# Two modulated transformer layers: differential attention, FFN, gated linear attention, expert routing

A Trainium2 kernel in raw Bass, and a series of changes to it. Each change is traced through the code, then its result is given.

The kernel runs two layers over 256 tokens of width 1024, held feature-first in `xT`: differential attention with a gated FFN, then chunked gated linear attention with a routed mixture of experts. The sync engine streams weight blocks through a ring of six slots, guarded by `landed` semaphores and by counts that tell when a slot has been used. The tensor engine writes projections in turn into PSUM banks 0 to 3 (`psum[f % 4]`) and uses banks 4 to 7 for most sums and states. The activation engine evacuates banks and computes squares, roots and exponentials, while the vector engine does normalisation, gating and residuals. Every hand-over is an explicit semaphore count: `s_fill` and `s_evac` number the projection fills, `s_root` numbers the roots through the offsets in `ROOT`, and `link` orders dependent instructions on one engine.

## The inputs

The reference program's inputs, by name, type and shape:

~~~text
x: float32 [1, 256, 1024]
c: float32 [1, 1024]
ada_w: float32 [2, 1024, 6144]
ada_b: float32 [2, 6144]
norm1_g: float32 [2, 1024]
norm2_g: float32 [2, 1024]
da_w_in: float32 [1, 1024, 3072]
da_q_gain: float32 [1, 2, 64]
da_k_gain: float32 [1, 2, 64]
da_lam_q1: float32 [1, 64]
da_lam_k1: float32 [1, 64]
da_lam_q2: float32 [1, 64]
da_lam_k2: float32 [1, 64]
da_subln_g: float32 [1, 128]
da_w_out: float32 [1, 1024, 1024]
gla_w_in: float32 [1, 1024, 3072]
gla_w_a1: float32 [1, 1024, 16]
gla_w_a2: float32 [1, 16, 512]
gla_b_a: float32 [1, 512]
gla_out_g: float32 [1, 256]
gla_w_out: float32 [1, 1024, 1024]
ffn_w1: float32 [1, 1024, 2816]
ffn_w3: float32 [1, 1024, 2816]
ffn_w2: float32 [1, 2816, 1024]
moe_router: float32 [1, 1024, 8]
moe_w1: float32 [1, 8, 1024, 3584]
moe_w3: float32 [1, 8, 1024, 3584]
moe_w2: float32 [1, 8, 3584, 1024]
~~~

## The kernel

This version passes the check below. Parts that the changes do not touch are left out, as marked.

~~~python
import math
from contextlib import ExitStack
import concourse.bass as bass
from concourse import mybir
ALU = mybir.AluOpType
ACT = mybir.ActivationFunctionType
AX_X = mybir.AxisListType.X
F32 = mybir.dt.float32
F32R = mybir.dt.float32r
I32 = mybir.dt.int32
P = 128
D = 1024
S = 256
TT = S // P
KT = D // P
CHUNK = 64
EPS = 1e-6
H = 8
DH = 64
LAMBDA_INIT = 0.8 - 0.6 * math.exp(-0.3 * 0)
GH = 4
DV = D // GH
NC = S // CHUNK
GLA_RANK = 16
GLA_TAU = 16.0
FFN = 2816
FT = FFN // P
NE = 8
EF = 3584
FW = 512
FPC = FW // P
ECW = [1024, 1024, 1024, 512]
ECH = len(ECW)
EHALF = EF // FW
NCH = (FFN + FW - 1) // FW
HIDDEN = -1e30
SLOTS = 6
SLOT = KT * FW
SUB = 1024
PPC = SLOT // SUB
PIECES = 5
OVER = 3
AHEAD = PIECES - 1
# ... lines 44 to 59 left out
def parts_of(c):
    return ECW[c] // FW
def stream_of_expert():
    order = []
    for c in range(ECH):
        order += [(what, c, part) for what in ("w1", "w3") for part in range(parts_of(c))]
        if c:
            order += [("w2", c - 1, part) for part in range(parts_of(c - 1))]
    return order + [("w2", ECH - 1, part) for part in range(parts_of(ECH - 1))]
def build(nc, t):
    order = stream_before_experts()
    index = {key: i for i, key in enumerate(order)}
    PRE = len(order)
    eorder = stream_of_expert()
    PER = len(eorder)
    EQ = PER * PPC
# ... lines 76 to 83 left out
    FQ = len(fpieces)
# ... lines 85 to 87 left out
    TURN_AT = {g_last["w3", c] + 2: c for c in range(ECH)}
    SPREAD_AT = 5
    PT_AT = g_last["w3", 0] + 5
    GAIN_AT = g_last["w3", 1] + 5
    GATHER_AT = g_last["w3", ECH - 1] + 5
    proj_rank = {k: i + 1 for i, k in enumerate([k for k in order if k[0][:-1] in ("in", "out")])}
    ada_rank = {k: i + 1 for i, k in enumerate([k for k in order if k[0].startswith("ada")])}
    ROOT = {"norm0": 0, "qk": 1, "sub": 9, "norm1": 13, "norm2": 14, "gla": 15, "norm3": 19}
    with ExitStack() as ctx:
        def sb(name, shape, dt=F32):
            return ctx.enter_context(nc.sbuf_tensor(name, shape, dt))
        def sem(name):
            return ctx.enter_context(nc.semaphore(name))
        with ExitStack() as of_mixers:
            def sb_mixer(name, shape):
                return of_mixers.enter_context(nc.sbuf_tensor(name, shape, F32))
            V = sb_mixer("V", [P, TT, D])
# ... lines 105 to 123 left out
        NPAR = 8 + 16 + 16 + 96 + 5
# ... lines 125 to 145 left out
        with ExitStack() as of_trunk:
            xT = of_trunk.enter_context(nc.sbuf_tensor("xT", [P, KT, S], F32))
            sq = of_trunk.enter_context(nc.sbuf_tensor("sq", [P, KT, S], F32))
        h_lo = sb("h_lo", [P, TT, D], F32R)
        h_hi = sb("h_hi", [P, TT, D], F32R)
        SUB_BANKS = (6, 0, 1, 2)
        psum = [ctx.enter_context(nc.psum_tensor(f"bank{i}", [P, 512], F32)) for i in range(8)]
        s_small = sem("s_small")
        s_late = sem("s_late")
        landed = [sem(f"landed{i}") for i in range(SLOTS)]
        s_ada = sem("s_ada")
        ada_used = sem("ada_used")
        s_const = sem("s_const")
        s_constv = sem("s_constv")
        s_tp = sem("s_tp")
        s_par = sem("s_par")
        s_cact = sem("s_cact")
        s_xt = sem("s_xt")
        s_x = sem("s_x")
        s_modp = sem("s_modp")
        s_mod = sem("s_mod")
        s_sq = sem("s_sq")
        s_ssq = sem("s_ssq")
        s_root = sem("s_root")
        s_hp = sem("s_hp")
        s_h = sem("s_h")
        s_fill = sem("s_fill")
# ... lines 173 to 208 left out
        s_kv = sem("s_kv")
        s_st = sem("s_st")
        s_go = sem("s_go")
        s_goe = sem("s_goe")
        s_gss = sem("s_gss")
        s_gn = sem("s_gn")
        s_lg = sem("s_lg")
        s_sel = sem("s_sel")
        s_pos = sem("s_pos")
        s_ht = sem("s_ht")
        s_hth = sem("s_hth")
        s_htl = sem("s_htl")
        s_dg = sem("s_dg")
# ... lines 222 to 254 left out
        s_chain = sem("s_chain")
        s_achain = sem("s_achain")
        s_gchain = sem("s_gchain")
        dist_i = sq[:, 0, :].bitcast(I32)
        slot_i = sq[:, 1, :].bitcast(I32)
        row_a, row_b = sq[:, 2, 0:P], sq[:, 3, 0:P]
        lam_in = sq[:, 4, :].rearrange("p (j d) -> p j d", j=4)
        lam_pr = sq[:, 5, 0:2 * DH].rearrange("p (j d) -> p j d", j=2)
        ba_row = work[:, 0, 1280:1792]
        wa1 = work[:, 0, 1792:1920].rearrange("p (k n) -> p k n", k=KT)
        wa2 = work[0:GLA_RANK, 1, 1536:2048]
        x_rows = work[:, :, 0:D]
        def att(h):
            w = work[:, h % 2, :]
            return {"t1": w[:, 0:512].rearrange("p (m s) -> p m s", m=2),
                    "t0": w[:, 512:768].rearrange("p (m s) -> p m s", m=2),
                    "d1": w[:, 768:1024], "d0": w[:, 1024:1152], "pt": w[:, 1152:1536]}
# ... lines 272 to 297 left out
        def slot(i, n=SLOT):
            return ring[:, i % SLOTS, 0:n]
        def chunk_in(w, c0, n):
            return w[:, c0:c0 + n].rearrange("(k p) n -> p k n", p=P)
        def ffn_width(f):
            return min(FW, FFN - f * FW)
# ... lines 304 to 319 left out
        def slot_view(i, k, n):
            return ring[:, i % SLOTS, 0:k * n].rearrange("p (k n) -> p k n", k=k)
# ... lines 322 to 333 left out
        def raw_tile(q):
            kind, f, j = fpieces[q]
            if kind == "w2":
                return slot_view(index[kind, f], ffn_width(f) // P, D)[:, j:j + 1, :]
            return slot_view(index[kind, f], KT, ffn_width(f))[:, :, j * P:(j + 1) * P]
        def split_tile(w, q):
            k = 1 if fpieces[q][0] == "w2" else KT
            return w[:, q % PIECES, :].rearrange("p (k n) -> p k n", k=k)
        def ring_slot(m, i):
            return PRE + m * PER + i
        def raw_piece(m, q):
            i, p = divmod(q, PPC)
            return ring[:, ring_slot(m, i) % SLOTS, p * SUB:(p + 1) * SUB]
        def piece_no(m, q):
            return FQ + m * EQ + q
        def wait_landed(eng, i):
            eng.wait_ge(landed[i % SLOTS], 16 * (i // SLOTS + 1))
        block = ctx.enter_context(nc.Block())
        @block.sync
        def _(sp):
# ... lines 354 to 358 left out
            for j, name in enumerate(("da_lam_q1", "da_lam_k1", "da_lam_q2", "da_lam_k2")):
                sp.dma_start(lam_in[:, j, :], t[name][0:1, :].to_broadcast([P, DH])).then_inc(s_small, 16)
            def wait_used(key):
                kind, f = key
                if kind.startswith("ada"):
                    sp.wait_ge(ada_used, ada_rank[key])
                elif kind in ("w1", "w3", "w2"):
                    sp.wait_ge(lo_done, fpiece[kind, f, ffn_width(f) // P - 1] + 1)
                else:
                    sp.wait_ge(s_fill, 2 * proj_rank[key])
            def load(i, key):
                if i >= SLOTS:
                    wait_used(order[i - SLOTS])
                src, k, n = source(key)
                sp.dma_start(slot_view(i, k, n), src).then_inc(landed[i % SLOTS], 16)
            for i, key in enumerate(order):
                load(i, key)
                if key == ("w1", 1):
                    sp.wait_ge(s_o, H)
                    sp.dma_start(ba_row[:, :], t["gla_b_a"][0:1, :].to_broadcast([P, 512])).then_inc(s_late, 16)
                    sp.dma_start(wa1[:, :, :], t["gla_w_a1"][0].rearrange("(k p) n -> p k n", p=P)).then_inc(s_late, 16)
                    sp.dma_start(wa2[:, :], t["gla_w_a2"][0]).then_inc(s_late, 16)
                    sp.dma_start(router[:, :, :], t["moe_router"][0].rearrange("(k p) n -> p k n", p=P)).then_inc(s_late, 16)
            for m in range(NE):
                for i in range(PER):
# ... lines 384 to 388 left out
                    src, k, n = expert_source(m, i)
                    sp.dma_start(slot_view(at, k, n), src).then_inc(landed[at % SLOTS], 16)
            sp.wait_ge(s_fin, 1)
            for tt in range(TT):
# ... lines 393 to 395 left out
        def _(pool):
            n = [0]
            def link(ins):
                n[0] += 1
                ins.then_inc(s_gchain, 1)
                pool.wait_ge(s_gchain, n[0])
            nc.gpsimd.memset(ident[:], 0.0).then_inc(s_gchain, 1)
            nc.gpsimd.memset(ones[:], 1.0).then_inc(s_gchain, 1)
            nc.gpsimd.memset(halves[:], 0.0).then_inc(s_gchain, 1)
            n[0] = 3
# ... lines 406 to 416 left out
            last.then_inc(s_const, 1)
            pool.wait_ge(s_gn, 8)
            link(nc.gpsimd.memset(lower_e, 1.0))
            nc.gpsimd.affine_select(out=before, in_=ones[:], compare_op=ALU.is_gt, fill=0.0, base=0,
# ... lines 421 to 424 left out
            for m in range(1, NE):
                for n in range(4):
                    tt, half = divmod(n, 2)
                    dst = x_acc[:, tt, half * 512:(half + 1) * 512]
                    pool.wait_ge(s_scb, 4 * (m - 1) + n + 1)
                    nc.gpsimd.tensor_tensor(dst, dst, scattered[:, n % 2, :], ALU.add).then_inc(s_add, 1)
        @block.tensor
        def _(pe):
# ... lines 433 to 453 left out
            def norm_sums(n, tiles=range(KT)):
                for k in tiles:
                    pe.wait_ge(s_sq, 8 * n + k + 1)
                    last = mm(psum[6][:, 0:S], ones[:], sq[:, k, :], start=(k == 0), stop=(k == KT - 1))
                if k == KT - 1:
                    last.then_inc(s_ssq, 1)
            def half_project(key, ready, token_major, g):
                i = index[key]
                w = slot_view(i, KT, FW)
                wait_landed(pe, i)
                src, signal, base = ready
                f = fill[0]
                if f >= 4:
                    pe.wait_ge(s_evac, f - 3)
                if token_major:
                    for k in range(KT):
                        pe.wait_ge(signal, base + k + 1)
                        last = mm(psum[f % 4][:, :], src[:, k, g * P:(g + 1) * P], w[:, k, :],
                                  start=(k == 0), stop=(k == KT - 1))
                else:
                    for j in range(2):
                        for k in range(KT):
                            pe.wait_ge(signal, base + k + 1)
                            m = 2 * g + j
                            last = mm(psum[f % 4][:, j * S:(j + 1) * S], w[:, k, m * P:(m + 1) * P], src[:, k, :],
                                      start=(k == 0), stop=(k == KT - 1))
                last.then_inc(s_fill, 1)
                fill[0] += 1
            def project(key, ready, token_major):
                for g in range(2):
                    half_project(key, ready, token_major, g)
            def qk_sums(f):
                pe.wait_ge(s_qsq, f + 1)
                if f >= 2:
                    pe.wait_ge(s_root, ROOT["qk"] + f - 1)
                mm(psum[4 + f % 2][:, :], halves[:], sq[:, 2 * (f % 4):2 * (f % 4) + 2, :],
                   start=True, stop=True).then_inc(s_qss, 1)
            norm_sums(0)
            pe.wait_ge(s_par, 1)
            pe.wait_ge(s_root, ROOT["norm0"] + 1)
            turn_third(0, 0)
            turn_third(0, 1)
# ... lines 496 to 520 left out
            def attend(h):
# ... lines 522 to 526 left out
                mm(psum[5][:, P:S], V[:, 1, h * P:(h + 1) * P], a["pt"][:, S:S + P], start=False,
                   stop=True).then_inc(s_o, 1)
            def head_sums(g):
                pe.wait_ge(s_oe, 2 * g + 2)
                mm(psum[SUB_BANKS[g]][:, :], ones[:], sq[:, 2 * g:2 * g + 2, :], start=True, stop=True).then_inc(s_oss, 1)
            pe.wait_ge(s_qn, 8)
            pe.wait_ge(s_evac, 12)
            scores(0)
            scores(1)
# ... lines 536 to 540 left out
                if h == H - 2:
                    pe.wait_ge(s_mx, H)
                    for g in range(3):
                        head_sums(g)
            head_sums(3)
            pe.sem_inc(w_free, PIECES)
            project(("out0", 0), (oT, s_on, 0), False)
            half_project(("out0", 1), (oT, s_on, 0), False, 0)
            norm_sums(1, range(0, 2))
            half_project(("out0", 1), (oT, s_on, 0), False, 1)
            norm_sums(1, range(2, KT))
            pe.wait_ge(s_evac, 16)
            def hidden(what, f, j):
                q = fpiece[what, f, j]
# ... lines 555 to 606 left out
            for tt in range(TT):
                mm(psum[4 + tt][:, :], a1T[:, tt * P:(tt + 1) * P], wa2[:, :], start=True,
                   stop=True).then_inc(s_z, 1)
            project(("in1", 1), h2, False)
            pe.wait_ge(s_la, 1)
# ... lines 612 to 633 left out
            last.then_inc(s_am, 1)
            def chunk_state(c):
                r0, tt = (c % 2) * CHUNK, c // 2
                if c:
                    pe.wait_ge(s_st, c)
                else:
                    pe.wait_ge(s_ame, 1)
                for g in range(GH):
                    last = mm(psum[4 + g // 2][:, (g % 2) * DV:(g % 2 + 1) * DV], kdt[r0:r0 + CHUNK, g * TT + tt, :],
                              V[r0:r0 + CHUNK, tt, g * DV:(g + 1) * DV], start=True, stop=True)
                last.then_inc(s_kv, 1)
            project(("in1", 4), h2, False)
            pe.wait_ge(s_evac, 24)
            chunk_state(0)
            half_project(("in1", 5), h2, False, 0)
            chunk_state(1)
            half_project(("in1", 5), h2, False, 1)
            chunk_state(2)
            def head_out_sums(g):
                pe.wait_ge(s_goe, g + 1)
                if g == 2:
                    pe.wait_ge(s_mod, 12)
                for v in range(2):
                    last = mm(psum[4 + g][:, 0:S], ones[:], rstd[:, 2 * g + v, :],
                              start=(v == 0), stop=(v == 1))
                last.then_inc(s_gss, 1)
            for g in range(GH):
                pe.wait_ge(s_evac, 25 + g)
                for v in range(2):
                    for tt in range(TT):
                        o = v * S + tt * P
                        mm(psum[g][:, o:o + P], V[:, tt, g * DV + v * P:g * DV + (v + 1) * P], am[:, g * TT + tt, :],
                           start=(v == 0 and tt == 0), stop=False, skip_group_check=True)
                if g == 0:
                    pe.wait_ge(s_st, NC - 1)
                for v in range(2):
                    for c in range(1, NC):
                        o = v * S + c * CHUNK
                        last = mm(psum[g][:, o:o + CHUNK], state[c - 1][:, g, v * P:(v + 1) * P],
                                  qd[:, g, c * CHUNK:(c + 1) * CHUNK], start=False, stop=True, skip_group_check=True)
                last.then_inc(s_go, 1)
                if g:
                    head_out_sums(g - 1)
            head_out_sums(GH - 1)
            project(("out1", 0), (oT, s_gn, 0), False)
            half_project(("out1", 1), (oT, s_gn, 0), False, 0)
            norm_sums(3, range(0, 2))
            half_project(("out1", 1), (oT, s_gn, 0), False, 1)
            norm_sums(3, range(2, KT))
            for tt in range(TT):
# ... lines 684 to 687 left out
            last.then_inc(s_lg, 1)
            pe.wait_ge(s_evac, 32)
            def tokens_first(n, src, bank, done):
                tt, half = divmod(n, 2)
                for k in range(4):
                    last = nc.tensor.transpose(psum[bank][:, k * P:(k + 1) * P],
                                               src[:, half * 4 + k, tt * P:(tt + 1) * P], ident[:])
                last.then_inc(done, 1)
# ... lines 696 to 707 left out
            mm(psum[7][:, 2 * NE:3 * NE], ones[:], selT[:, 0, :], start=True, stop=False)
            mm(psum[7][:, 2 * NE:3 * NE], ones[:], selT[:, 1, :], start=False, stop=True).then_inc(s_pos, 1)
            def gather(m):
                pe.wait_ge(s_P, m + 1)
# ... lines 712 to 719 left out
            def spread(m):
                pe.wait_ge(s_eye, m)
                for n in range(4):
                    tt, half = divmod(n, 2)
                    to, own = PmT[:, tt * P:(tt + 1) * P], slice(half * 512, (half + 1) * 512)
                    mm(psum[2 + n][:, :], to, hg_1[0][:, (m - 1) % 2, own], start=True, stop=False)
                    mm(psum[2 + n][:, :], to, hg_1[1][:, (m - 1) % 2, own], start=False, stop=True).then_inc(s_sct, 1)
            def slots_turned(m):
                pe.wait_ge(s_gs, m + 1)
# ... lines 729 to 734 left out
            def expert(m):
                for q in range(EQ):
                    i, p = divmod(q, PPC)
                    what, c, part = eorder[i]
                    Q = piece_no(m, q)
# ... lines 740 to 819 left out
        def _(act):
            A = nc.scalar.activation
            n_link = [0]
            def link(ins):
                n_link[0] += 1
                ins.then_inc(s_achain, 1)
                act.wait_ge(s_achain, n_link[0])
            def rows(dst, r0, src, n):
                act.dma_start(dst[r0:r0 + n, :], src).then_inc(s_small, 16)
            rows(row_a, 0, t["c"].rearrange("o (k p) -> (o k) p", p=P), 8)
            rows(row_a, 8, t["norm1_g"].rearrange("l (k p) -> (l k) p", p=P), 16)
# ... lines 831 to 835 left out
            act.wait_ge(s_lam, 1)
            A(lam[:, 2:4], lam[:, 0:2], ACT.Exp).then_inc(s_lame, 1)
            def squares(n):
                if n == 0:
                    act.wait_ge(s_constv, 1)
                for k in range(KT):
                    act.wait_ge(s_x, 8 * n + k + 1)
                    A(sq[:, k, :], xT[:, k, :], ACT.Square).then_inc(s_sq, 1)
            tiles_done = [0]
            def split_up_to(q_end):
                while tiles_done[0] <= min(q_end, FQ - 1):
                    q = tiles_done[0]
                    kind, f, j = fpieces[q]
                    wait_landed(act, index[kind, f])
                    act.wait_ge(w_free, q + 1)
                    A(split_tile(w_hi, q), raw_tile(q), ACT.Copy).then_inc(hi_done, 1)
                    tiles_done[0] += 1
            def shift(n):
                l, second = divmod(n, 2)
                c = 24 if second else 0
                act.wait_ge(s_mod, 6 * l + (4 if second else 1))
                for k in range(KT):
                    act.wait_ge(s_hp, 8 * n + k + 1)
                    if n == 1:
                        A(hg_hi[:, k, :], sq[:, k, :], ACT.Identity, bias=mod[:, l, c + k:c + k + 1]).then_inc(s_nr, 1)
                    else:
                        A(hT[:, k, :], hT[:, k, :], ACT.Identity, bias=mod[:, l, c + k:c + k + 1]).then_inc(s_h, 1)
            def evac(f, dst, func=ACT.Copy):
                act.wait_ge(s_fill, f + 1)
                A(dst, psum[f % 4][:, :], func).then_inc(s_evac, 1)
            def root(dst, src, kind):
                A(dst, src, ACT.Sqrt, bias=eps[:, kind:kind + 1]).then_inc(s_root, 1)
            def load_sqrt_table():
                link(A(small[:, 0, 14:15], eps[:, 0:1], ACT.Sqrt))
            def norm_root(n):
                act.wait_ge(s_ssq, n + 1)
                root(rstd[:, 0, :], psum[6][:, 0:S], 0)
            def qk_root(f):
                act.wait_ge(s_qss, f + 1)
                if f >= 2:
                    act.wait_ge(s_qn, f - 1)
                root(rstd[:, 2 * (f % 2) + 2:2 * (f % 2) + 4, :], psum[4 + f % 2][:, :], 1)
            for b in range(4):
                act.wait_ge(s_xt, b + 1)
                A(xT[:, 2 * b:2 * b + 2, :], psum[b][:, :], ACT.Copy).then_inc(s_x, 2)
            act.wait_ge(s_const, 1)
            squares(0)
            norm_root(0)
            shift(0)
            for f in range(8):
# ... lines 886 to 888 left out
                else:
                    act.wait_ge(s_qss, f - 3)
                A(sq[:, 2 * (f % 4):2 * (f % 4) + 2, :], psum[f % 4][:, :], ACT.Square).then_inc(s_qsq, 1)
                evac(f, (bufA if f < 4 else bufB)[:, 2 * (f % 4):2 * (f % 4) + 2, :])
                if f % 2 == 1 and f >= 3:
# ... lines 894 to 900 left out
            def exponentials(h):
                a = att(h)
                act.wait_ge(s_mx, h + 1)
                nm = small[:, h % 2, :]
                for m in range(2):
                    A(a["t1"][:, m, :], a["t1"][:, m, :], ACT.Exp, bias=nm[:, m:m + 1], accum_out=nm[:, 4 + m:5 + m])
                    last = A(a["t0"][:, m, :], a["t0"][:, m, :], ACT.Exp, bias=nm[:, 2 + m:3 + m],
                             accum_out=nm[:, 6 + m:7 + m])
                last.then_inc(s_ex, 1)
            def head_rstd():
                for g in range(4):
                    act.wait_ge(s_oss, g + 1)
                    A(rstd[:, 2 * g:2 * g + 2, :], psum[SUB_BANKS[g]][:, :], ACT.Ln, bias=eps[:, 2:3]).then_inc(s_achain, 1)
                n_link[0] += 4
                act.wait_ge(s_achain, n_link[0])
                for g in range(4):
                    A(rstd[:, 2 * g:2 * g + 2, :], rstd[:, 2 * g:2 * g + 2, :], ACT.Exp, scale=-0.5).then_inc(s_root, 1)
            def head_out(h):
                act.wait_ge(s_o, h + 1)
                if h == 0:
                    act.wait_ge(s_qss, 8)
                A(sq[:, h, :], psum[5][:, 0:S], ACT.Square)
                A(oT[:, h, :], psum[5][:, 0:S], ACT.Copy).then_inc(s_oe, 1)
            exponentials(0)
            for h in range(H):
                if h + 1 < H:
                    exponentials(h + 1)
                act.wait_ge(s_pt, h + 1)
                A(att(h)["pt"], psum[4][:, 0:3 * P], ACT.Copy).then_inc(s_pte, 1)
                head_out(h)
            head_rstd()
            split_up_to(AHEAD)
            load_sqrt_table()
            squares(1)
            norm_root(1)
            shift(1)
            for q, (what, f, j) in enumerate(fpieces):
                split_up_to(q + AHEAD)
                if what == "w3":
                    g = f * FPC + j
                    act.wait_ge(w_free, PIECES + q + 1)
                    if g >= 4:
                        act.wait_ge(s_prod, g - 3)
                    A(silu_f[:, g % 4, :], psum[4 + g % 2][:, 0:S], ACT.Silu).then_inc(s_silu, 1)
                    act.wait_ge(s_prod, g + 1)
                    o = j % 2 * S
                    A(hid_hi[:, f % 2, j // 2, o:o + S], prod_f[:, g % 4, :], ACT.Copy).then_inc(s_hidh, 1)
            load_sqrt_table()
            squares(2)
            norm_root(2)
            shift(2)
            act.wait_ge(s_a1, 1)
            A(a1T, psum[4][0:GLA_RANK, 0:S], ACT.Copy).then_inc(s_a1e, 1)
            for f in (16, 17):
                evac(f, bufA[:, 2 * (f - 16):2 * (f - 16) + 2, :])
            act.wait_ge(s_zb, 2)
            link(A(le, le, ACT.Exp, scale=-1.0))
            A(le, le, ACT.Ln, bias=ones[:, 0:1]).then_inc(s_ln, 1)
            for f in (18, 19):
                evac(f, bufA[:, 2 * (f - 16):2 * (f - 16) + 2, :])
            act.wait_ge(s_b, 1)
            for g in range(2):
                A(bT[:, 2 * g:2 * g + 2, :], psum[4 + g][:, :], ACT.Copy)
                A(eb[:, 2 * g:2 * g + 2, :], psum[4 + g][:, :], ACT.Exp)
                A(ei[:, 2 * g:2 * g + 2, :], psum[4 + g][:, :], ACT.Exp, scale=-1.0).then_inc(s_be, 1)
            act.wait_ge(s_dd, 1)
            A(dd[:, :, :], dd[:, :, :], ACT.Exp).then_inc(s_ed, 1)
            for f in (20, 21):
                evac(f, V[:, f % 2, 0:512])
            act.wait_ge(s_kdt, 1)
            A(kdt[:, 0:4, :], psum[4][:, :], ACT.Copy)
            A(kdt[:, 4:8, :], psum[5][:, :], ACT.Copy).then_inc(s_kde, 1)
            for f in (22, 23):
                evac(f, V[:, f % 2, 512:1024])
            for f in range(24, 28):
                evac(f, bufB[:, 2 * (f - 24):2 * (f - 24) + 2, :], ACT.Silu)
            act.wait_ge(s_qd, 3)
            act.wait_ge(s_st, NC - 1)
            def head_out_root(g):
                act.wait_ge(s_gss, g + 1)
                root(bufA[:, g, :], psum[4 + g][:, 0:S], 3)
            for g in range(GH):
                act.wait_ge(s_go, g + 1)
                A(rstd[:, 2 * g:2 * g + 2, :], psum[g][:, :], ACT.Square)
                A(oT[:, 2 * g:2 * g + 2, :], psum[g][:, :], ACT.Copy).then_inc(s_goe, 1)
                if g:
                    head_out_root(g - 1)
            head_out_root(GH - 1)
            def split_to(Q_end, m_end):
                while tiles_done[0] <= min(Q_end, piece_no(m_end, EQ - 1)):
                    Q = tiles_done[0]
                    m, q = divmod(Q - FQ, EQ)
                    if q % PPC == 0:
                        wait_landed(act, ring_slot(m, q // PPC))
                    act.wait_ge(w_free, Q + 1)
                    A(w_hi[:, Q % PIECES, :], raw_piece(m, q), ACT.Copy).then_inc(hi_done, 1)
                    tiles_done[0] += 1
            act.wait_ge(s_gn, 8)
            split_to(piece_no(0, AHEAD - 1), NE - 1)
            squares(3)
            norm_root(3)
            shift(3)
            for n in range(4):
                act.wait_ge(s_ht, n + 1)
                tt, half = divmod(n, 2)
                A(h_hi[:, tt, half * 512:(half + 1) * 512], psum[n][:, :], ACT.Copy).then_inc(s_hth, 1)
            for n in range(4):
                act.wait_ge(s_xt2, n + 1)
                tt, half = divmod(n, 2)
                A(x_acc[:, tt, half * 512:(half + 1) * 512], psum[5 + n % 2][:, :], ACT.Copy).then_inc(s_xa, 1)
            act.wait_ge(s_lgm, 1)
            A(rt[:, 4, :], rt[:, 3, :], ACT.Exp).then_inc(s_rexp, 1)
            link(A(small[:, 1, 15:16], ones[:, 0:1], ACT.Silu))
            def gathered(m):
                act.wait_ge(s_gt, 2 * m + 1)
                for g in range(2):
                    last = A(hg_1[0][:, m % 2, g * 512:(g + 1) * 512], psum[g][:, :], ACT.Copy)
                last.then_inc(s_gh, 1)
            def take_spread(m, n):
                act.wait_ge(s_sct, 4 * (m - 1) + n + 1)
                if 4 * (m - 1) + n - 1 > 0:
                    act.wait_ge(s_add, 4 * (m - 1) + n - 1)
                A(scattered[:, n % 2, :], psum[2 + n][:, :], ACT.Copy).then_inc(s_scb, 1)
            def high_out(m):
                act.wait_ge(s_yt, m + 1)
                act.wait_ge(s_gge, m + 1)
                for half in range(2):
                    own = slice(half * 512, (half + 1) * 512)
                    last = A(hg_1[0][:, m % 2, own], y_raw[:, own], ACT.Copy, scale=gcol[:, 0:1])
                last.then_inc(s_yh, 1)
            def load_over(e, m, i):
                at = ring_slot(m, i)
                act.wait_ge(slot_left, at - SLOTS - PRE + 1)
                src, k, n = expert_source(e, i)
                act.dma_start(slot_view(at, k, n), src).then_inc(landed[at % SLOTS], 16)
            def expert(m, over=None):
                m_end = max(m, NE - 1)
# ... lines 1038 to 1041 left out
                for q in range(EQ):
# ... lines 1043 to 1062 left out
                    if q == PT_AT + 1:
                        act.wait_ge(s_gg, m + 1)
                        A(PmT[:, :], psum[7][:, 0:S], ACT.Copy)
                        A(gcol[:, :], psum[7][:, S:S + 1], ACT.Copy).then_inc(s_gge, 1)
                    if q == GAIN_AT + 1 and m == 0:
                        act.wait_ge(s_g2, 1)
# ... lines 1069 to 1097 left out
        def _(dve):
            v = nc.vector
            n_link = [0]
            def link(ins):
                n_link[0] += 1
                ins.then_inc(s_chain, 1)
                dve.wait_ge(s_chain, n_link[0])
            dve.wait_ge(s_tp, 1)
            v.tensor_copy(par[:, 0:88], psum[7][:, 0:88])
# ... lines 1107 to 1131 left out
            def ada_steps(count):
                for _ in range(count):
                    chunk, k = divmod(ada_done[0], KT)
                    key = ada_order[chunk]
                    n = chunk // 2
                    w = slot_view(index[key], KT, FW)
                    acc = ada_acc[:, n % 2, (chunk % 2) * FW:(chunk % 2 + 1) * FW]
                    if k == 0:
                        wait_landed(dve, index[key])
                        if n >= 2:
                            dve.wait_ge(s_modp, n - 1)
                        v.tensor_scalar(acc, w[:, 0, :], c_act[:, 0:1], None, ALU.mult).then_inc(s_ada, 1)
                    else:
                        dve.wait_ge(s_ada, chunk * (KT - 1) + k)
                        step = v.scalar_tensor_tensor(acc, w[:, k, :], c_act[:, k:k + 1], acc, ALU.mult, ALU.add)
                        if k == KT - 1:
                            step.then_inc(ada_used, 1)
                        else:
                            step.then_inc(s_ada, 1)
                    ada_done[0] += 1
            def mod_third(l, third):
                dve.wait_ge(s_modp, 6 * l + third + 1)
                m = mod[:, l, 8 * third:8 * third + 8]
                for half in range(2):
                    last = v.tensor_reduce(m[:, 4 * half:4 * half + 4],
                                           psum[6 + half][:, :].rearrange("p (j c) -> p j c", j=4), AX_X, ALU.add)
                link(last)
                v.tensor_tensor(m, m, par[:, AB + 48 * l + 8 * third:AB + 48 * l + 8 * third + 8],
                                ALU.add).then_inc(s_mod, 1)
            def gains(n):
                l, second = divmod(n, 2)
                dve.wait_ge(s_mod, 6 * l + (5 if second else 2))
                c = 32 if second else 8
                g = (N2 if second else N1) + 8 * l
                link(v.scalar_tensor_tensor(cols[:, n, :], mod[:, l, c:c + 8], 1.0, par[:, g:g + 8], ALU.add, ALU.mult))
                link(v.tensor_scalar(cols[:, n, :], cols[:, n, :], math.sqrt(D), None, ALU.mult))
            def invert_root(n):
                dve.wait_ge(s_root, ROOT[f"norm{n}"] + 1)
                link(v.reciprocal(rstd[:, 0, :], rstd[:, 0, :]))
            def normalise(n):
                r = rstd[:, 0, :]
                if n == 3:
                    dve.wait_ge(s_fill, 8 * (n + 1))
                if n == 2:
                    dve.wait_ge(w_free, PIECES + FQ)
                for k in range(KT):
                    v.scalar_tensor_tensor((sq if n == 1 else hT)[:, k, :], xT[:, k, :], cols[:, n, k:k + 1], r, ALU.mult,
                                           ALU.mult).then_inc(s_hp, 1)
            ada_steps(2 * KT)
            invert_root(0)
            ada_steps(KT)
            mod_third(0, 0)
            ada_steps(KT)
            mod_third(0, 1)
            gains(0)
            normalise(0)
            ada_steps(2 * KT)
            for f in range(8):
                dve.wait_ge(s_root, ROOT["qk"] + f + 1)
                dve.wait_ge(s_evac, f + 1)
                dst = (bufA if f < 4 else bufB)[:, 2 * (f % 4):2 * (f % 4) + 2, :]
                r = rstd[:, 2 * (f % 2) + 2:2 * (f % 2) + 4, :]
                link(v.reciprocal(r, r))
                v.scalar_tensor_tensor(dst, dst, gq[:, f // 4:f // 4 + 1], r, ALU.mult, ALU.mult).then_inc(s_qn, 1)
                if f == 3:
                    mod_third(0, 2)
                if f == 7:
                    mod_third(0, 3)
                if f % 2 == 1:
                    ada_steps(KT)
            def biased(h):
# ... lines 1203 to 1214 left out
                v.tensor_reduce(nm[:, 0:2], a["t1"], AX_X, ALU.max, negate=True)
                v.tensor_reduce(nm[:, 2:4], a["t0"], AX_X, ALU.max, negate=True).then_inc(s_mx, 1)
            def differ(h):
                a = att(h)
# ... lines 1219 to 1230 left out
            def head_norm(g):
                dve.wait_ge(s_root, ROOT["sub"] + g + 1)
                r = rstd[:, 2 * g:2 * g + 2, :]
                v.scalar_tensor_tensor(oT[:, 2 * g:2 * g + 2, :], oT[:, 2 * g:2 * g + 2, :], gq[:, 2:3], r,
                                       ALU.mult, ALU.mult).then_inc(s_on, 2)
# ... lines 1236 to 1246 left out
            def split_up_to(q_end):
                while tiles_done[0] <= min(q_end, FQ - 1):
                    q = tiles_done[0]
                    dve.wait_ge(hi_done, q + 1)
                    v.tensor_tensor(split_tile(w_lo, q), raw_tile(q), split_tile(w_hi, q).bitcast(F32),
                                    ALU.subtract).then_inc(lo_done, 1)
                    tiles_done[0] += 1
            def residual(l, f0):
                dve.wait_ge(s_mod, 6 * l + 3)
                for g in range(4):
                    f = f0 + g
                    dve.wait_ge(s_fill, f + 1)
                    for j in range(2):
                        m = 2 * g + j
                        last = v.scalar_tensor_tensor(xT[:, m, :], psum[f % 4][:, j * S:(j + 1) * S],
                                                      mod[:, l, 16 + m:17 + m], xT[:, m, :], ALU.mult, ALU.add)
                        if j == 0:
                            last.then_inc(s_x, 1)
                    last.then_inc(s_evac, 1)
                    dve.wait_ge(s_evac, f + 1)
                    dve.sem_inc(s_x, 1)
            residual(0, 12)
            gains(1)
            split_up_to(0)
            invert_root(1)
            normalise(1)
            for k in range(KT):
                dve.wait_ge(s_nr, k + 1)
                v.scalar_tensor_tensor(hg_lo[:, k, :], sq[:, k, :], mod[:, 0, 24 + k:25 + k],
                                       hg_hi[:, k, :].bitcast(F32), ALU.add, ALU.subtract).then_inc(s_h, 1)
            for q, (what, f, j) in enumerate(fpieces):
# ... lines 1278 to 1294 left out
                    dve.wait_ge(s_y, m // 2 + 1)
                else:
                    dve.wait_ge(w_free, PIECES + FQ)
                v.scalar_tensor_tensor(xT[:, m, :], psum[m // 2][:, (m % 2) * S:(m % 2 + 1) * S],
                                       mod[:, 0, 40 + m:41 + m], xT[:, m, :], ALU.mult, ALU.add).then_inc(s_x, 1)
            gains(2)
            invert_root(2)
            normalise(2)
            mod_third(1, 4)
            ada_steps(KT)
            dve.wait_ge(s_late, 64)
            for tt in range(TT):
                dve.wait_ge(s_z, tt + 1)
# ... lines 1308 to 1315 left out
            v.tensor_tensor(d16, b16[:, :, CHUNK - 1:CHUNK].to_broadcast([P, GH * NC, CHUNK]), b16,
                            ALU.subtract).then_inc(s_dd, 1)
            dve.wait_ge(s_evac, 20)
            v.scalar_tensor_tensor(qd, gq_t, float(P) ** -0.5, eb, ALU.mult, ALU.mult).then_inc(s_qd, 1)
            v.tensor_tensor(ki, gk_t, ei, ALU.mult).then_inc(s_qd, 1)
# ... lines 1321 to 1331 left out
            for c in range(NC - 1):
                dve.wait_ge(s_kv, c + 1)
                for g in range(GH):
# ... lines 1335 to 1337 left out
                    else:
                        last = v.scalar_tensor_tensor(state[c][:, g, :], state[c - 1][:, g, :],
                                                      eb[:, g, (c + 1) * CHUNK - 1:(c + 1) * CHUNK], kv,
                                                      ALU.mult, ALU.add)
                last.then_inc(s_st, 1)
                dve.wait_ge(s_st, c + 1)
            dve.wait_ge(s_evac, 28)
            for g in range(GH):
                dve.wait_ge(s_goe, g + 1)
                for w in range(2):
                    o = oT[:, 2 * g + w, :]
                    last = v.scalar_tensor_tensor(o, o, gq[:, 3 + w:4 + w], bufB[:, 2 * g + w, :], ALU.mult, ALU.mult)
                r = bufA[:, g:g + 1, :]
                dve.wait_ge(s_root, ROOT["gla"] + g + 1)
                n_link[0] += 2
                last.then_inc(s_chain, 1)
                v.reciprocal(r, r).then_inc(s_chain, 1)
                dve.wait_ge(s_chain, n_link[0])
                o = oT[:, 2 * g:2 * g + 2, :]
                v.tensor_tensor(o, o, r.to_broadcast([P, 2, S]), ALU.mult).then_inc(s_gn, 2)
            residual(1, 28)
            gains(3)
            invert_root(3)
            normalise(3)
            r3 = [rt[:, j, :].rearrange("p (t e) -> p t e", t=TT) for j in range(9)]
            sel, tmp, ex, lg = r3[0], r3[3], r3[4], r3[5]
            mx = rt[:, 6, :]
            dve.wait_ge(s_tables, 1)
            dve.wait_ge(s_lg, 1)
# ... lines 1367 to 1397 left out
            def dispatch(m, e):
                own = slice(e, e + 1) if isinstance(e, int) else bass.ds(e, 1)
                for tt in range(TT):
                    last = v.tensor_scalar(Pm[:, tt, :], slot_no[:], posx[:, int(m >= NE), tt, own], None, ALU.is_equal)
                last.then_inc(s_P, 1)
            def gates_of(e):
                own = slice(e, e + 1) if isinstance(e, int) else bass.ds(e, 1)
                v.tensor_copy(gsel[:, :], gate[:, :, own].rearrange("p t o -> p (t o)")).then_inc(s_gs, 1)
# ... lines 1406 to 1411 left out
            def gains_apart():
                for k in range(KT):
                    last = v.tensor_scalar(diag[:, k, :], ident[:], mod[:, 1, 40 + k:41 + k], None, ALU.mult)
                last.then_inc(s_dg, 1)
# ... lines 1416 to 1429 left out
            def split_to(Q_end, m_end):
                while tiles_done[0] <= min(Q_end, piece_no(m_end, EQ - 1)):
                    Q = tiles_done[0]
                    m, q = divmod(Q - FQ, EQ)
                    dve.wait_ge(hi_done, Q + 1)
                    v.tensor_tensor(w_lo[:, Q % PIECES, :], raw_piece(m, q), w_hi[:, Q % PIECES, :].bitcast(F32),
                                    ALU.subtract).then_inc(lo_done, 1)
                    tiles_done[0] += 1
            def gathered(m):
                dve.wait_ge(s_gt, 2 * m + 2)
                for g in range(2):
                    last = v.tensor_copy(hg_1[1][:, m % 2, g * 512:(g + 1) * 512], psum[6 + g][:, :])
                last.then_inc(s_gl, 1)
            def raw_out(m):
                dve.wait_ge(w_free, PIECES + piece_no(m, EQ))
                for half in range(2):
                    own = slice(half * 512, (half + 1) * 512)
                    last = v.tensor_tensor(y_raw[:, own], psum[2 + half][:, :], g2bc[:, own], ALU.mult)
                last.then_inc(s_yt, 1)
# ... lines 1449 to 1455 left out
            def expert(m, over=None):
# ... lines 1457 to 1491 left out
                if m >= NE - 1:
# ... lines 1493 to 1496 left out
                    for n in range(4):
                        tt, half = divmod(n, 2)
                        dve.wait_ge(s_sct, 4 * m + n + 1)
                        dst = x_acc[:, tt, half * 512:(half + 1) * 512]
                        v.tensor_tensor(dst, dst, psum[2 + n][:, :], ALU.add).then_inc(s_scb, 1)
                    dve.wait_ge(s_scb, 4 * (m + 1))
            split_to(piece_no(0, 1), NE - 1)
# ... lines 1504 to 1517 left out
INPUTS = ["x", "c", "ada_w", "ada_b", "norm1_g", "norm2_g", "da_w_in", "da_q_gain", "da_k_gain", "da_lam_q1",
# ... lines 1519 to 1521 left out
def kernel(**inputs):
# ... lines 1523 to 1527 left out
    for name in INPUTS:
# ... lines 1529 to 1532 left out
        t[name] = nc.dram_tensor(f"in_{name}", a.shape, mybir.dt.from_np(a.dtype), kind="ExternalInput").ap()
    t["out"] = nc.dram_tensor("out_x", (1, S, D), F32, kind="ExternalOutput").ap()
# ... lines 1535 to 1538 left out
~~~

## The check

Each version is built for the chip and then run in the instruction-level simulator with its race detector on. The run must end, and the outputs must be finite and agree with the reference within bounds. A version can fail by a data race (a PSUM bank conflict among them), a semaphore race, a deadlock, NaN or inf, wrong values, a read of memory that it has not written, or a refusal by the build. The simulator fills memory that was never written with NaN and refuses most reads of bytes that still belong to an earlier tile.

## Change 1, to the kernel above

~~~diff
--- before.py
+++ after.py
@@ -1341,20 +1341,17 @@
                                                       ALU.mult, ALU.add)
                 last.then_inc(s_st, 1)
                 dve.wait_ge(s_st, c + 1)
-            dve.wait_ge(s_evac, 28)
             for g in range(GH):
-                dve.wait_ge(s_goe, g + 1)
+                dve.wait_ge(s_root, ROOT["gla"] + g + 1)
+                r = bufA[:, g:g + 1, :]
+                link(v.reciprocal(r, r))
+                o = oT[:, 2 * g:2 * g + 2, :]
+                link(v.tensor_tensor(o, o, r.to_broadcast([P, 2, S]), ALU.mult))
+                dve.wait_ge(s_evac, 25 + g)
                 for w in range(2):
                     o = oT[:, 2 * g + w, :]
-                    last = v.scalar_tensor_tensor(o, o, gq[:, 3 + w:4 + w], bufB[:, 2 * g + w, :], ALU.mult, ALU.mult)
-                r = bufA[:, g:g + 1, :]
-                dve.wait_ge(s_root, ROOT["gla"] + g + 1)
-                n_link[0] += 2
-                last.then_inc(s_chain, 1)
-                v.reciprocal(r, r).then_inc(s_chain, 1)
-                dve.wait_ge(s_chain, n_link[0])
-                o = oT[:, 2 * g:2 * g + 2, :]
-                v.tensor_tensor(o, o, r.to_broadcast([P, 2, S]), ALU.mult).then_inc(s_gn, 2)
+                    v.scalar_tensor_tensor(o, o, gq[:, 3 + w:4 + w], bufB[:, 2 * g + w, :], ALU.mult,
+                                           ALU.mult).then_inc(s_gn, 1)
             residual(1, 28)
             gains(3)
             invert_root(3)
~~~

The change makes the vector engine apply each head's reciprocal root to `oT` first and the `bufB` gate last, drops its `s_goe` wait, and increments `s_gn` once per tile. Two things are to be checked: whether the `s_root` wait also covers the activation engine's write of that head's `oT`, and whether `s_evac` at `25 + g` covers the `bufB` tiles read for head `g`.

The activation engine writes `oT[:, 2 * g:2 * g + 2, :]` with the `ACT.Copy` that increments `s_goe`. The tensor engine passes `pe.wait_ge(s_goe, g + 1)` before the matmuls of `head_out_sums(g)`, the last of which increments `s_gss`. `head_out_root(g)` waits for `s_gss` at `g + 1` and then adds one to `s_root`. Ahead of the heads that semaphore stands at 1 + 8 + 4 + 1 + 1 = 15, which is `ROOT["gla"]`. A count of 16 + g therefore lies behind root g, its sums and the copy of that head's `oT`.

`evac(f, ...)` for f = 24 to 27 writes `bufB[:, 2 * (f - 24):2 * (f - 24) + 2, :]` and makes increments 25 to 28 of `s_evac`. At `25 + g` tiles 2g and 2g + 1 are written, exactly the two that head g reads.

Each `link` makes the reciprocal and then the product complete before the next reader. Two increments per head bring `s_gn` to 8, and `pe.wait_ge(signal, base + k + 1)` meets tile k after its gate, its last write.

Verdict: it passes the check.

Result: the version passed the check.

## Change 2, to the kernel above

~~~diff
--- before.py
+++ after.py
@@ -972,20 +972,30 @@
             A(kdt[:, 4:8, :], psum[5][:, :], ACT.Copy).then_inc(s_kde, 1)
             for f in (22, 23):
                 evac(f, V[:, f % 2, 512:1024])
-            for f in range(24, 28):
+            def take_gate(f):
                 evac(f, bufB[:, 2 * (f - 24):2 * (f - 24) + 2, :], ACT.Silu)
+            def take_head(g):
+                act.wait_ge(s_go, g + 1)
+                A(rstd[:, 2 * g:2 * g + 2, :], psum[6 + g % 2][:, :], ACT.Square)
+                A(oT[:, 2 * g:2 * g + 2, :], psum[6 + g % 2][:, :], ACT.Copy).then_inc(s_goe, 1)
+            def head_out_root(g):
+                act.wait_ge(s_gss, g + 1)
+                root(bufA[:, g, :], psum[4 + g % 2][:, 0:S], 3)
+            for f in range(24, 27):
+                take_gate(f)
+            load_sqrt_table()
             act.wait_ge(s_qd, 3)
             act.wait_ge(s_st, NC - 1)
-            def head_out_root(g):
-                act.wait_ge(s_gss, g + 1)
-                root(bufA[:, g, :], psum[4 + g][:, 0:S], 3)
-            for g in range(GH):
-                act.wait_ge(s_go, g + 1)
-                A(rstd[:, 2 * g:2 * g + 2, :], psum[g][:, :], ACT.Square)
-                A(oT[:, 2 * g:2 * g + 2, :], psum[g][:, :], ACT.Copy).then_inc(s_goe, 1)
-                if g:
-                    head_out_root(g - 1)
-            head_out_root(GH - 1)
+            take_head(0)
+            take_head(1)
+            head_out_root(0)
+            head_out_root(1)
+            take_head(2)
+            take_head(3)
+            head_out_root(2)
+            head_out_root(3)
+            take_gate(27)
+            load_sqrt_table()
             def split_to(Q_end, m_end):
                 while tiles_done[0] <= min(Q_end, piece_no(m_end, EQ - 1)):
                     Q = tiles_done[0]
~~~

The change makes the activation engine read head outputs from `psum[6 + g % 2]` and sums from `psum[4 + g % 2]`, and moves the last gate after all heads. Two things are to be checked: whether the tensor engine writes those results into the banks now read, and whether its `s_evac` wait at `25 + g` can be met for every head before `take_gate(27)` runs.

In its `for g in range(GH):` the tensor engine writes head g into `psum[g]`, banks 0 to 3, and `head_out_sums(g)` writes `psum[4 + g]`. `take_head(g)` reads banks 6 and 7, and the sums agree only for g = 0 and 1. Heads so read are wrong, but values are compared only once a run has ended.

The same loop opens each head with `pe.wait_ge(s_evac, 25 + g)`. Ahead of the heads the activation engine runs `for f in range(24, 27):`, which brings `s_evac` to 27. Heads 0, 1 and 2 ask for 25, 26 and 27 and raise `s_go` to 3. `take_head(0)`, `take_head(1)`, both roots on `s_gss` 1 and 2, and `take_head(2)` all pass.

Head 3 asks for 28. The 28th increment belongs to `take_gate(27)`, which stands behind `take_head(3)` in the activation engine's order. `take_head(3)` waits for `s_go` 4, which head 3's last matmul gives. Each engine waits for the other, and the vector engine stops at `dve.wait_ge(s_evac, 28)`.

Verdict: it deadlocks.

Result: the version deadlocked.

~~~text
DeadlockException: Deadlock detected!
simulate(): machine quiescent with 51 timeline(s) still parked — deadlock:
  core 0 I-12062: parked on SemWait { wait: SyncWait { sync_type: semaphore, id: 163, ant_name: Some("s_go"), wait_mode: sem_ge_imm, wait_value: Some(4), wait_reg: None }, receive_overhead_ns: 8 }
  core 0 I-12063: parked on DeviceAcquire { device: Engine { engine: Activation, component: WAIT_STAGE }, role: OTHER, parts: DeviceParts { mask: 65535, mode: 0 } }
  core 0 I-12065: parked on DeviceAcquire { device: Engine { engine: Activation, component: WAIT_STAGE }, role: OTHER, parts: DeviceParts { mask: 65535, mode: 0 } }
  core 0 I-12067: parked on DeviceAcquire { device: Engine { engine: Activation, component: WAIT_STAGE }, role: OTHER, parts: DeviceParts { mask: 65535, mode: 0 } }
[cut]
~~~

## Change 3, on top of change 1

~~~diff
--- before.py
+++ after.py
@@ -544,6 +544,7 @@
                         head_sums(g)
             head_sums(3)
             pe.sem_inc(w_free, PIECES)
+            pe.wait_ge(s_root, ROOT["sub"] + 4)
             project(("out0", 0), (oT, s_on, 0), False)
             half_project(("out0", 1), (oT, s_on, 0), False, 0)
             norm_sums(1, range(0, 2))
@@ -642,39 +643,52 @@
                     last = mm(psum[4 + g // 2][:, (g % 2) * DV:(g % 2 + 1) * DV], kdt[r0:r0 + CHUNK, g * TT + tt, :],
                               V[r0:r0 + CHUNK, tt, g * DV:(g + 1) * DV], start=True, stop=True)
                 last.then_inc(s_kv, 1)
-            project(("in1", 4), h2, False)
-            pe.wait_ge(s_evac, 24)
-            chunk_state(0)
-            half_project(("in1", 5), h2, False, 0)
-            chunk_state(1)
-            half_project(("in1", 5), h2, False, 1)
-            chunk_state(2)
-            def head_out_sums(g):
-                pe.wait_ge(s_goe, g + 1)
-                if g == 2:
+            def head_within(g):
+                if g == 0:
                     pe.wait_ge(s_mod, 12)
-                for v in range(2):
-                    last = mm(psum[4 + g][:, 0:S], ones[:], rstd[:, 2 * g + v, :],
-                              start=(v == 0), stop=(v == 1))
-                last.then_inc(s_gss, 1)
-            for g in range(GH):
-                pe.wait_ge(s_evac, 25 + g)
+                if g >= 2:
+                    pe.wait_ge(s_goe, g - 1)
                 for v in range(2):
                     for tt in range(TT):
                         o = v * S + tt * P
-                        mm(psum[g][:, o:o + P], V[:, tt, g * DV + v * P:g * DV + (v + 1) * P], am[:, g * TT + tt, :],
-                           start=(v == 0 and tt == 0), stop=False, skip_group_check=True)
-                if g == 0:
-                    pe.wait_ge(s_st, NC - 1)
+                        mm(psum[6 + g % 2][:, o:o + P], V[:, tt, g * DV + v * P:g * DV + (v + 1) * P],
+                           am[:, g * TT + tt, :], start=(v == 0 and tt == 0), stop=False, skip_group_check=True)
+            def head_across(g):
+                pe.wait_ge(s_st, NC - 1)
                 for v in range(2):
                     for c in range(1, NC):
                         o = v * S + c * CHUNK
-                        last = mm(psum[g][:, o:o + CHUNK], state[c - 1][:, g, v * P:(v + 1) * P],
+                        last = mm(psum[6 + g % 2][:, o:o + CHUNK], state[c - 1][:, g, v * P:(v + 1) * P],
                                   qd[:, g, c * CHUNK:(c + 1) * CHUNK], start=False, stop=True, skip_group_check=True)
                 last.then_inc(s_go, 1)
-                if g:
-                    head_out_sums(g - 1)
-            head_out_sums(GH - 1)
+            def head_out_sums(g):
+                pe.wait_ge(s_goe, g + 1)
+                if g >= 2:
+                    pe.wait_ge(s_root, ROOT["gla"] + g - 1)
+                for v in range(2):
+                    last = mm(psum[4 + g % 2][:, 0:S], ones[:], rstd[:, 2 * g + v, :],
+                              start=(v == 0), stop=(v == 1))
+                last.then_inc(s_gss, 1)
+            half_project(("in1", 4), h2, False, 0)
+            pe.wait_ge(s_evac, 24)
+            chunk_state(0)
+            half_project(("in1", 4), h2, False, 1)
+            chunk_state(1)
+            head_within(0)
+            head_within(1)
+            chunk_state(2)
+            half_project(("in1", 5), h2, False, 0)
+            head_across(0)
+            head_across(1)
+            head_out_sums(0)
+            head_within(2)
+            head_out_sums(1)
+            head_across(2)
+            head_within(3)
+            head_across(3)
+            head_out_sums(2)
+            head_out_sums(3)
+            half_project(("in1", 5), h2, False, 1)
             project(("out1", 0), (oT, s_gn, 0), False)
             half_project(("out1", 1), (oT, s_gn, 0), False, 0)
             norm_sums(3, range(0, 2))
@@ -972,20 +986,30 @@
             A(kdt[:, 4:8, :], psum[5][:, :], ACT.Copy).then_inc(s_kde, 1)
             for f in (22, 23):
                 evac(f, V[:, f % 2, 512:1024])
-            for f in range(24, 28):
+            def take_gate(f):
                 evac(f, bufB[:, 2 * (f - 24):2 * (f - 24) + 2, :], ACT.Silu)
+            def take_head(g):
+                act.wait_ge(s_go, g + 1)
+                A(rstd[:, 2 * g:2 * g + 2, :], psum[6 + g % 2][:, :], ACT.Square)
+                A(oT[:, 2 * g:2 * g + 2, :], psum[6 + g % 2][:, :], ACT.Copy).then_inc(s_goe, 1)
+            def head_out_root(g):
+                act.wait_ge(s_gss, g + 1)
+                root(bufA[:, g, :], psum[4 + g % 2][:, 0:S], 3)
+            for f in range(24, 27):
+                take_gate(f)
+            load_sqrt_table()
             act.wait_ge(s_qd, 3)
             act.wait_ge(s_st, NC - 1)
-            def head_out_root(g):
-                act.wait_ge(s_gss, g + 1)
-                root(bufA[:, g, :], psum[4 + g][:, 0:S], 3)
-            for g in range(GH):
-                act.wait_ge(s_go, g + 1)
-                A(rstd[:, 2 * g:2 * g + 2, :], psum[g][:, :], ACT.Square)
-                A(oT[:, 2 * g:2 * g + 2, :], psum[g][:, :], ACT.Copy).then_inc(s_goe, 1)
-                if g:
-                    head_out_root(g - 1)
-            head_out_root(GH - 1)
+            take_head(0)
+            take_head(1)
+            head_out_root(0)
+            head_out_root(1)
+            take_head(2)
+            take_head(3)
+            head_out_root(2)
+            head_out_root(3)
+            take_gate(27)
+            load_sqrt_table()
             def split_to(Q_end, m_end):
                 while tiles_done[0] <= min(Q_end, piece_no(m_end, EQ - 1)):
                     Q = tiles_done[0]
~~~

The change moves head outputs to banks 6 and 7, alternates sums between banks 4 and 5, interleaves heads with the gate projections, and adds an `s_root` wait before `out0`. Two things are to be checked: whether each of banks 4 to 7 has been fully read before its next write, and whether all engines' waits can be met in the new order with `take_gate(27)` last.

Banks 4 and 5 carry `chunk_state` products until the vector engine raises `s_st` to 3, for which `head_across` waits before the first sums. `head_out_sums(2)` and `head_out_sums(3)` wait for `s_root` 16 and 17, the roots that read sums 0 and 1. `mod_third` reads banks 6 and 7, and `s_mod` 12 counts all 2 × 6 of them. The starting version already asks that count before head 2's sums, which the vector engine's heads need, so the twelfth precedes those heads. No printed line of the state loop calls `mod_third`, so it precedes that loop too and does not depend on `chunk_state(2)`, which now stands behind the `s_mod` wait. `chunk_state(0)` keeps its waits for `s_evac` 24 and `s_ame` 1 and comes ahead of `head_within(0)`. `head_within(2)` and `head_within(3)` wait for `s_goe` 1 and 2, raised by the copy that follows the square.

Gates 24 to 26 need fills issued before `head_across(0)`. `take_head(0)` and `take_head(1)` need `s_go` 1 and 2, and they raise `s_goe` to 2. That admits `head_within(2)`, sums 1 and `head_within(3)`, so `s_go` reaches 4 before any wait for `s_root` 16.

The last fill, 27, asks for `s_evac` 24, and `take_gate(27)` makes 28. The wait before `out0` asks for 13, which `head_rstd` reaches from `head_sums` already issued.

Verdict: it passes the check.

Result: the version passed the check.

## Change 4, on top of change 3

~~~diff
--- before.py
+++ after.py
@@ -544,7 +544,6 @@
                         head_sums(g)
             head_sums(3)
             pe.sem_inc(w_free, PIECES)
-            pe.wait_ge(s_root, ROOT["sub"] + 4)
             project(("out0", 0), (oT, s_on, 0), False)
             half_project(("out0", 1), (oT, s_on, 0), False, 0)
             norm_sums(1, range(0, 2))
@@ -1365,17 +1364,20 @@
                                                       ALU.mult, ALU.add)
                 last.then_inc(s_st, 1)
                 dve.wait_ge(s_st, c + 1)
+            dve.wait_ge(s_evac, 28)
             for g in range(GH):
-                dve.wait_ge(s_root, ROOT["gla"] + g + 1)
-                r = bufA[:, g:g + 1, :]
-                link(v.reciprocal(r, r))
-                o = oT[:, 2 * g:2 * g + 2, :]
-                link(v.tensor_tensor(o, o, r.to_broadcast([P, 2, S]), ALU.mult))
-                dve.wait_ge(s_evac, 25 + g)
+                dve.wait_ge(s_goe, g + 1)
                 for w in range(2):
                     o = oT[:, 2 * g + w, :]
-                    v.scalar_tensor_tensor(o, o, gq[:, 3 + w:4 + w], bufB[:, 2 * g + w, :], ALU.mult,
-                                           ALU.mult).then_inc(s_gn, 1)
+                    last = v.scalar_tensor_tensor(o, o, gq[:, 3 + w:4 + w], bufB[:, 2 * g + w, :], ALU.mult, ALU.mult)
+                r = bufA[:, g:g + 1, :]
+                dve.wait_ge(s_root, ROOT["gla"] + g + 1)
+                n_link[0] += 2
+                last.then_inc(s_chain, 1)
+                v.reciprocal(r, r).then_inc(s_chain, 1)
+                dve.wait_ge(s_chain, n_link[0])
+                o = oT[:, 2 * g:2 * g + 2, :]
+                v.tensor_tensor(o, o, r.to_broadcast([P, 2, S]), ALU.mult).then_inc(s_gn, 2)
             residual(1, 28)
             gains(3)
             invert_root(3)
~~~

The change removes the tensor engine's `s_root` wait before `out0` and restores the vector engine's gate-first order behind a single `s_evac` wait for 28. Two things are to be checked: whether `s_evac` can reach 28 without any vector-engine head work, and whether `s_on` orders the `SUB_BANKS` reads in `head_rstd` before `project(("out0", 0), ...)` writes those banks.

The 28th increment of `s_evac` is `take_gate(27)`, behind all heads and roots on the activation engine, which need `s_go` and `s_gss` up to 4. For these the tensor engine waits on `s_goe` and `s_root`, both raised by the activation engine, on `s_mod` 12, and on `s_st` 3. The state loop that raises `s_st` stands above the new `dve.wait_ge(s_evac, 28)`. Fill 27 asks for `s_evac` 24, and `project(("out1", 0), ...)`, which asks for `s_gn`, comes after it. So 28 is reached while the vector engine is parked. Each head then adds 2 to `n_link[0]`, matched by two `s_chain` increments, and 2 to `s_gn`.

`head_rstd` reads banks 6, 0, 1 and 2 with four `ACT.Ln`, adds 4 to `n_link[0]` and waits for `s_achain` before any `ACT.Exp` raises `s_root` above 9. `head_norm(0)` waits for 10 and then adds 2 to `s_on`. The first `out0` matmul waits for `s_on` 1, so its write to bank 0, and the later writes to banks 1, 2 and 6, follow all four reads.

Verdict: it passes the check.

Result: the version passed the check.

## Change 5, on top of change 3

~~~diff
--- before.py
+++ after.py
@@ -544,7 +544,6 @@
                         head_sums(g)
             head_sums(3)
             pe.sem_inc(w_free, PIECES)
-            pe.wait_ge(s_root, ROOT["sub"] + 4)
             project(("out0", 0), (oT, s_on, 0), False)
             half_project(("out0", 1), (oT, s_on, 0), False, 0)
             norm_sums(1, range(0, 2))
@@ -1202,7 +1201,6 @@
                     v.scalar_tensor_tensor((sq if n == 1 else hT)[:, k, :], xT[:, k, :], cols[:, n, k:k + 1], r, ALU.mult,
                                            ALU.mult).then_inc(s_hp, 1)
             ada_steps(2 * KT)
-            invert_root(0)
             ada_steps(KT)
             mod_third(0, 0)
             ada_steps(KT)
~~~

The change removes the tensor engine's `s_root` wait before the `out0` projection and the vector engine's `invert_root(0)` call. Two things are to be checked: whether the reads of `SUB_BANKS` in `head_rstd` finish before `project(("out0", 0), ...)` writes those banks, and whether `normalise(0)` reads `rstd[:, 0, :]` only after `norm_root(0)` and as a reciprocal root.

`head_rstd` issues four `ACT.Ln` reads of banks 6, 0, 1 and 2, adds 4 to `n_link[0]` and waits for `s_achain`. After that wait an `ACT.Exp` raises `s_root` to 10, `head_norm(0)` waits for 10, and it adds 2 to `s_on`. The first `out0` matmul waits for `s_on` 1, so all four bank reads precede the projection's writes.

`norm_root(0)` leaves `rstd[:, 0, :]` as `ACT.Sqrt` of the sum of squares plus `eps`. The tensor engine passes `pe.wait_ge(s_root, ROOT["norm0"] + 1)` before `turn_third(0, 0)`, and `mod_third(0, 0)` waits for `s_modp`, so the read in `normalise(0)` comes after that write. `invert_root(0)` held the `v.reciprocal` that turned this root over.

Now `normalise(0)` computes `xT` times `cols` times the root itself. Each token of `hT` is scaled by an extra factor, sum of squares plus `eps`, which differs from token to token, and `shift(0)` then adds an unscaled bias. Query and key roots cancel a pure scale, but `V` carries the factor into the attention sum. The output is wrong.

Verdict: it gives wrong values.

Result: the version gave wrong values.

~~~text
output 0 (1, 256, 1024): relative error 5.861e-01 (under 2e-2 is asked for); farthest at (0, 175, 551): -1.1896599531173706 for 5.708791255950928
~~~
